# Feed-forward, SSD and S5 mixer, feed-forward block with RMS norms

A Trainium2 kernel in Tile, and a series of changes to it. Each change is traced through the code, then its result is given.

The kernel runs one model block on 1024 positions by 1024 features: a gated feed-forward, a mixer that joins an SSD branch and an S5 branch, a second feed-forward and a last norm. Activations lie with features on partitions in two halves of 512 positions, and large products use `F32R` high and low parts on TensorE. `wino_prep` and `wino` replace some of the mixer's input products by seven half-size ones, after six plain units have used `h` directly; the preparation then rewrites `h` and `rb` in place. `ssd_scan` walks eight chunks of 128 positions per group, carrying a state from chunk to chunk, while DRAM tiles hold intermediate results. Tile pools give slots by tag, and the dependencies between traced instructions order the engines and DMAs.

## The inputs

The reference program's inputs, by name, type and shape:

~~~text
x: float32 [1, 1024, 1024]
ffn1_norm: float32 [1, 1024]
ffn1_w_gate: float32 [1, 1024, 2816]
ffn1_w_up: float32 [1, 1024, 2816]
ffn1_w_down: float32 [1, 2816, 1024]
mix_norm: float32 [1, 1024]
w_in: float32 [1, 1024, 9248]
conv_w: float32 [1, 4, 4096]
conv_b: float32 [1, 4096]
s5_A_re: float32 [1, 64, 64]
s5_A_im: float32 [1, 64, 64]
s5_log_dt: float32 [1, 64]
s5_B_re: float32 [1, 64, 64, 16]
s5_B_im: float32 [1, 64, 64, 16]
s5_C_re: float32 [1, 64, 16, 64]
s5_C_im: float32 [1, 64, 16, 64]
s5_D: float32 [1, 1024]
s5_w_glu: float32 [1, 1024, 1024]
s5_b_glu: float32 [1, 1024]
ssd_A_log: float32 [1, 32]
ssd_dt_bias: float32 [1, 32]
ssd_D: float32 [1, 32]
ssd_norm: float32 [1, 2048]
w_proj_s5: float32 [1, 1024, 1024]
w_proj_ssd: float32 [1, 2048, 1024]
b_gate: float32 [1, 2048]
w_out: float32 [1, 1024, 1024]
ffn2_norm: float32 [1, 1024]
ffn2_w_gate: float32 [1, 1024, 2816]
ffn2_w_up: float32 [1, 1024, 2816]
ffn2_w_down: float32 [1, 2816, 1024]
final_norm: float32 [1024]
~~~

## The kernel

This version passes the check below. Parts that the changes do not touch are left out, as marked.

~~~python
from contextlib import ExitStack
import concourse.bass as bass
import concourse.tile as tile
from concourse import mybir
F32 = mybir.dt.float32
F32R = mybir.dt.float32r
I32 = mybir.dt.int32
AF = mybir.ActivationFunctionType
ALU = mybir.AluOpType
PSUM = bass.MemoryType.PSUM
DRAM = bass.MemoryType.DRAM
D = 1024
L = 1024
KT = 8
NH = 2
TW = 512
DFF = 2816
NF = DFF // 128
EPS = 1e-6
NG = 8
UPLAIN = 6
STH = 1
HELD = 4
DTJOB = 4
DTPRI = 800
FILL = 1, 1, 5, 1
S5T = 5
NPL1, NPL2 = 6, 1
NCH = 8
NCONST, NCP = 528, 272
# ... lines 31 to 37 left out
MAGIC = 12582912.0
U0, Z0, XS0, B0, C0, G0 = 0, 8, 24, 40, 48, 56
def bc(ap, n, axis):
    v = ap.unsqueeze(axis)
    s = list(v.shape)
    s[axis] = n
    return v.to_broadcast(s)
class Block:
    def __init__(self, tc, I, ctx):
        self.tc, self.nc, self.I, self.ctx = tc, tc.nc, I, ctx
        nc = self.nc
        pool = lambda name, bufs, **kw: ctx.enter_context(tc.tile_pool(name=name, bufs=bufs, reuse_waits="tile", **kw))
# ... lines 50 to 56 left out
        self.consts = cp.tile([128, NCP], F32, name="consts")
# ... lines 58 to 61 left out
        self.ones = cp.tile([128, 128], F32, name="ones")
        nc.gpsimd.memset(self.ones, 1.0)
        self.gains = cp.tile([128, 4 * KT], F32, name="gains")
        nc.scalar.dma_start(out=self.gains, in_=I["gains"])
        self.bgate = cp.tile([128, 16], F32, name="bgate")
        nc.scalar.dma_start(out=self.bgate, in_=I["bgate"])
        self.bglu = cp.tile([128, 8], F32, name="bglu")
# ... lines 69 to 71 left out
        self.magic = cp.tile([128, 8], I32, name="magic")
        nc.gpsimd.memset(self.magic, 0x5F3759DF)
    def nm(self, s):
        self.nname += 1
        return f"{s}_{self.nname}"
    def pool(self, name, bufs, **kw):
        return self.tc.tile_pool(name=name, bufs=bufs, reuse_waits="tile", **kw)
    def unit(self, src):
        nc = self.nc
        raw = self.wp.tile([128, 1024], F32, name=self.nm("wraw"), tag="raw", bufs=2)
        nc.sync.dma_start(out=raw, in_=src)
        res = []
        for i in range(2):
            r = raw[:, i * TW:(i + 1) * TW]
            hi = self.wp.tile([128, TW], F32R, name=self.nm("whi"), tag="whi", bufs=3)
            nc.scalar.copy(hi, r)
            lo = self.wp.tile([128, TW], F32R, name=self.nm("wlo"), tag="wlo", bufs=3)
            nc.vector.tensor_tensor(out=lo, in0=r, in1=hi.bitcast(F32), op=ALU.subtract)
            res.append((hi, lo))
        return res
# ... lines 92 to 96 left out
    def split(self, src, pool, tag, bufs=None):
        nc = self.nc
        kw = dict(bufs=bufs) if bufs else {}
        hi = pool.tile([128, TW], F32R, name=self.nm(tag + "h"), tag=tag + "h", **kw)
        nc.scalar.copy(hi, src)
        lo = pool.tile([128, TW], F32R, name=self.nm(tag + "l"), tag=tag + "l", **kw)
        nc.vector.tensor_tensor(out=lo, in0=src, in1=hi.bitcast(F32), op=ALU.subtract)
        return hi, lo
    def rstd_bcast(self, sums, n, rbs=None):
        nc, p = self.nc, self.np_
        w = 4 * len(sums)
        pst = self.psB.tile([128, w], F32, name=self.nm("pst"), tag="b")
        for i, parts in enumerate(sums):
            for t in range(4):
                for j, s in enumerate(parts):
                    nc.tensor.matmul(pst[:, 4 * i + t:4 * i + t + 1], lhsT=s[:, t * 128:(t + 1) * 128],
                                     rhs=self.ones[:, 0:1], start=(j == 0), stop=(j == len(parts) - 1))
        col = lambda nme, dt=F32: p.tile([128, 8], dt, name=self.nm(nme), tag=nme, bufs=2)[:, 0:w]
        v = col("nv")
        nc.vector.tensor_scalar(out=v, in0=pst, scalar1=1.0 / n, scalar2=EPS, op0=ALU.mult, op1=ALU.add)
        yi = col("nyi", I32)
        nc.vector.tensor_scalar(out=yi, in0=v.bitcast(I32), scalar1=1, scalar2=None, op0=ALU.logical_shift_right)
        nc.vector.tensor_tensor(out=yi, in0=self.magic[:, 0:w], in1=yi, op=ALU.subtract)
        y = yi.bitcast(F32)
        t1, nv = col("nt"), col("nhv")
        nc.vector.tensor_scalar(out=nv, in0=v, scalar1=-0.5, scalar2=None, op0=ALU.mult)
        for _ in range(3):
            nc.vector.tensor_tensor(out=t1, in0=y, in1=y, op=ALU.mult)
            nc.vector.tensor_tensor(out=t1, in0=t1, in1=nv, op=ALU.mult)
            nc.vector.scalar_tensor_tensor(out=y, in0=t1, scalar=1.5, in1=y, op0=ALU.add, op1=ALU.mult)
        out = []
        for i in range(len(sums)):
            dg = p.tile([128, TW], F32, name=self.nm("dg"), tag="ndg", bufs=2)
            self.tt(dg.rearrange("p (t i) -> p t i", t=4), bc(self.ident, 4, 1), bc(y[:, 4 * i:4 * i + 4], 128, 2),
                    ALU.mult)
            psr = self.psB.tile([128, TW], F32, name=self.nm("psr"), tag="b")
            nc.tensor.matmul(psr, lhsT=self.ones, rhs=dg, start=True, stop=True)
            rb = rbs[i] if rbs else p.tile([128, TW], F32, name=self.nm("rb"), tag="nrb", bufs=2)
            nc.scalar.copy(rb, psr)
            out.append(rb)
        return out
    def sumsq(self, sums, x, k):
        nc = self.nc
        if k in (0, KT - 1):
            sums.append(self.np_.tile([128, TW], F32, name=self.nm("ss"), tag="nss" if k == 0 else "nsl", bufs=2))
            nc.scalar.activation(sums[-1], x, AF.Square)
        else:
            sq = self.np_.tile([128, TW], F32, name=self.nm("sq"), tag="nsq", bufs=2)
            nc.scalar.activation(sq, x, AF.Square)
            self.tt(sums[0], sums[0], sq, ALU.add, nc.gpsimd)
    def norm(self, x, gidx, rp, by_half=False):
# ... lines 148 to 150 left out
        rb = [rp.tile([128, TW], F32, name=self.nm("rbm"), tag="rbm", bufs=2) for _ in range(NH)]
        def one(k, hf):
            gc = self.gains[:, gidx * KT + k:gidx * KT + k + 1]
            hi = self.hp.tile([128, TW], F32R, name=self.nm("hh"), tag="hh", bufs=16)
            nc.scalar.activation(hi, x[k][hf], AF.Copy, scale=gc)
            lo = self.hp.tile([128, TW], F32R, name=self.nm("hl"), tag="hl", bufs=16)
# ... lines 157 to 170 left out
    def lin(self, u, h, by_half=False):
        res = [self.psA.tile([128, TW], F32, name=self.nm("ps"), tag="a") for _ in range(NH)]
        for i, hf in [(i, hf) for hf in range(NH) for i in range(2)] if by_half else \
                [(i, hf) for i in range(2) for hf in range(NH)]:
            hi, lo = u[i]
            for k in range(4):
                c = slice(k * 128, (k + 1) * 128)
                kk = 4 * i + k
                self.mm3(res[hf], hi[:, c], lo[:, c], h[hf][kk][0], h[hf][kk][1], kk == 0, kk == KT - 1)
        return res
    def down(self, src, act, by_half=False):
        for hfs in ([(0,), (1,)] if by_half else [(0, 1)]):
            for i in range(2):
                for j, (hi, lo) in enumerate(self.unit(src[i])):
                    for m in range(4 * i + 2 * j, 4 * i + 2 * j + 2):
                        for hf in hfs:
                            ps = self.psA.tile([128, TW], F32, name=self.nm("pd"), tag="a")
# ... lines 188 to 191 left out
    def wino_prep(self, h, rb, tp, pool, keep=None):
        G, A, S, M = self.nc.gpsimd, ALU.add, ALU.subtract, ALU.mult
        self.ops = {"B11": h[0][:4], "B21": h[0][4:], "B22": h[1][4:], "T4": h[1][:4], "T1": [], "T2": [], "T3": []}
        ops = self.ops
        p2 = [tp.tile([128, TW], F32, name=self.nm("p2"), tag="p2", bufs=2) for _ in range(NH)]
        for hf in range(NH):
            self.ts(p2[hf].bitcast(I32), rb[hf].bitcast(I32), 0x7F800000, ALU.bitwise_and)
        b21s = []
        for k in range(4):
            q = []
            for i, hf in ((0, 1), (0, 0), (1, 1), (1, 0)):
                hi, lo = h[hf][k + 4 * i]
                t = tp.tile([128, TW], F32, name=self.nm("tb"), tag=f"tb{i}{hf}", bufs=1 if (i, hf) != (1, 0) else 4)
                self.tt(t, hi.bitcast(F32), lo.bitcast(F32), A, G)
                self.tt(t, t, p2[hf], M)
                q.append(t)
            b12, b11, b22, b21 = q
            self.tt(b11, b12, b11, S, G)
            ops["T1"].append(self.split(b11, pool, "t", bufs=12))
            self.tt(b12, b22, b12, S, G)
            ops["T3"].append(self.split(b12, pool, "t", bufs=12))
            self.tt(b22, b22, b11, S, G)
            ops["T2"].append(self.split(b22, pool, "t", bufs=12))
            self.tt(b21, b22, b21, S, G)
            b21s.append(b21)
            yield
        n = 0
        for name in ("B11", "B12", "B21", "T4", "B22"):
            if name == "B12" and keep is None:
                continue
            for k, (hi, lo) in enumerate(ops["T4" if name == "B12" else name]):
                if name == "T4":
                    self.nc.scalar.copy(hi, b21s[k])
                    self.tt(lo, b21s[k], hi.bitcast(F32), S)
                    continue
                for j, t in enumerate((hi, lo)):
                    self.tt(t, t.bitcast(F32), p2[name in ("B12", "B22")], M, G if n % 2 else None)
                    n += 1
                    if name == "B12":
                        self.nc.sync.dma_start(out=keep[k, j], in_=t.bitcast(F32))
        for r in rb:
            self.ts(r.bitcast(I32), r.bitcast(I32), 0x007FFFFF, ALU.bitwise_and, 0x3F800000, ALU.bitwise_or)
    def wsplit(self, src):
        hi = self.wp.tile([128, TW], F32R, name=self.nm("whi"), tag="whi", bufs=3)
        self.nc.scalar.copy(hi, src)
        lo = self.wp.tile([128, TW], F32R, name=self.nm("wlo"), tag="wlo", bufs=3)
        self.tt(lo, src, hi.bitcast(F32), ALU.subtract)
        return hi, lo
    def wino(self, src, ops, fp, cbufs=8):
        nc, G = self.nc, self.nc.gpsimd
        A, S = ALU.add, ALU.subtract
        raw = []
        for i in range(2):
            r = self.wp.tile([128, 1024], F32, name=self.nm("wraw"), tag="raw", bufs=2)
            nc.sync.dma_start(out=r, in_=src[i])
            raw += [r[:, 0:TW], r[:, TW:2 * TW]]
        a11, a12, a21, a22 = raw
        s1, s2, s3 = (fp.tile([128, TW], F32, name=self.nm("ws"), tag="ws", bufs=3) for _ in range(3))
        self.tt(s1, a21, a22, A, G)
        self.tt(s2, s1, a11, S, G)
        self.tt(s3, a11, a21, S, G)
        tmp = lambda: fp.tile([128, TW], F32, name=self.nm("ct"), tag="ct", bufs=cbufs)
        def prod(w, b):
            ps = self.psA.tile([128, TW], F32, name=self.nm("pw"), tag="a")
            hi, lo = w
            for k in range(4):
                c = slice(k * 128, (k + 1) * 128)
                self.mm3(ps, hi[:, c], lo[:, c], ops[b][k][0], ops[b][k][1], k == 0, k == 3)
            return ps
        p = prod(self.wsplit(a11), "B11")
        c11 = tmp()
        nc.scalar.copy(c11, p)
        yield None
        p = prod(self.wsplit(s2), "T2")
        c12 = tmp()
        self.tt(c12, p, c11, A)
        yield None
        p = prod(self.wsplit(a12), "B21")
        self.tt(c11, p, c11, A)
        yield 0, 0, c11
        self.tt(s2, a12, s2, S, G)
        p = prod(self.wsplit(s3), "T3")
        c21 = tmp()
        self.tt(c21, p, c12, A)
        yield None
        p = prod(self.wsplit(s1), "T1")
        c22 = tmp()
        self.tt(c22, p, c21, A)
        yield 1, 1, c22
        self.tt(c12, p, c12, A)
        p = prod(self.wsplit(a22), "T4")
        self.tt(c21, c21, p, S)
        yield 1, 0, c21
        p = prod(self.wsplit(s2), "B22")
        self.tt(c12, p, c12, A)
        yield 0, 1, c12
    def silu(self, s, pg, rb):
        self.tt(s, pg, rb, ALU.mult)
        self.nc.scalar.activation(s, s, AF.Silu)
        self.tt(s, s, rb, ALU.mult)
    def ffn_chunk(self, c, x, h, rb, pre, fp, tp, step, w0=None):
        nc = self.nc
        M = ALU.mult
        src = [self.I[pre + s][2 * c:2 * c + 2] for s in ("gate", "up")]
        act = [[None] * 2 for _ in range(NH)]
        for ft in range(2):
            sil = []
            for hf, pg in enumerate(self.lin(w0 if w0 and ft == 0 else self.unit(src[0][ft]), h, w0 and ft == 0)):
                s = tp.tile([128, TW], F32, name=self.nm("sil"), tag="sil", bufs=2)
# ... lines 301 to 313 left out
    def ffn_wino(self, chunks, x, rb, pre, fp, tp):
        nc = self.nc
        M = ALU.mult
# ... lines 317 to 332 left out
    def ffn(self, x, h, rb, pre, nplain, after, side=None, w0=None):
        NC = NF // 2
        with self.pool("f" + pre, 1) as fp:
# ... lines 336 to 342 left out
            with self.pool("wt" + pre, 1) as wt:
# ... lines 344 to 349 left out
                with self.pool("na" + pre, 1) as self.np_:
                    return after()
    def ts(self, out, x, s1, op0, s2=None, op1=None, eng=None):
        kw = dict(op1=op1) if op1 is not None else {}
        (eng or self.nc.vector).tensor_scalar(out=out, in0=x, scalar1=s1, scalar2=s2, op0=op0, **kw)
    def tt(self, out, a, b, op, eng=None):
        (eng or self.nc.vector).tensor_tensor(out=out, in0=a, in1=b, op=op)
    def stt(self, out, a, s, b, op0, op1):
        self.nc.vector.scalar_tensor_tensor(out=out, in0=a, scalar=s, in1=b, op0=op0, op1=op1)
    def exp(self, tmp, out, x):
        M, A, S = ALU.mult, ALU.add, ALU.subtract
        n = x.shape[1]
        t, k, q = (tmp(c, n) for c in ("et", "ek", "eq"))
        bi = tmp("eb", n, I32)
        self.ts(t, x, -104.0, ALU.max, 89.0, ALU.min)
        self.ts(k, t, LOG2E, M, MAGIC, A)
        self.ts(k, k, MAGIC, S)
        self.stt(t, k, -LN2HI, t, M, A)
        self.stt(t, k, -LN2LO, t, M, A)
        self.ts(q, t, 1.0 / 5040, M)
        for c in (1 / 720, 1 / 120, 1 / 24, 1 / 6, 0.5, 1.0):
            self.stt(q, q, c, t, A, M)
        self.ts(t, k, 0.5, M, MAGIC, A)
        self.ts(t, t, MAGIC, S)
        self.tt(k, k, t, S)
        self.ts(bi, t, 127.0, A, 8388608.0, M)
        self.stt(q, q, 1.0, bi.bitcast(F32), A, M)
        self.ts(bi, k, 127.0, A, 8388608.0, M)
        self.tt(out, q, bi.bitcast(F32), M)
    def mix_consts(self, cp):
        nc, I = self.nc, self.I
        self.convw = cp.tile([128, 160], F32, name="convw")
        nc.sync.dma_start(out=self.convw, in_=I["convw"])
        self.ssdn = cp.tile([128, 16], F32, name="ssdn")
        nc.sync.dma_start(out=self.ssdn, in_=I["ssdn"])
        self.dhead = cp.tile([128, 16], F32, name="dhead")
        nc.sync.dma_start(out=self.dhead, in_=I["dhead"])
        nc.vector.tensor_scalar(out=self.dhead, in0=self.dhead, scalar1=0.5, scalar2=None, op0=ALU.mult)
        cm = cp.tile([128, 4, 256], F32, name="cm")
        nc.sync.dma_start(out=cm, in_=self.cmD)
        self.dth, self.acum, self.dec, self.de = (cm[:, i] for i in range(4))
    def ssd_dt_in(self, h, rb, tp):
        nc, I = self.nc, self.I
        wd = self.wp.tile([128, 2 * TW], F32, name="wdt", tag="raw", bufs=2)[:, 0:256]
        nc.sync.dma_start(out=wd, in_=I["wdt"])
        whi = self.wp.tile([128, TW], F32R, name="wdth", tag="whi", bufs=3)[:, 0:256]
        nc.scalar.copy(whi, wd)
        wlo = self.wp.tile([128, TW], F32R, name="wdtl", tag="wlo", bufs=3)[:, 0:256]
        self.tt(wlo, wd, whi.bitcast(F32), ALU.subtract)
        dtT = []
        for hf in range(NH):
            ps = self.psA.tile([128, TW], F32, name=self.nm("psdt"), tag="a")
            for k in range(KT):
                c = slice(k * 32, (k + 1) * 32)
                self.mm3(ps[0:32, :], whi[:, c], wlo[:, c], h[hf][k][0], h[hf][k][1], k == 0, k == KT - 1)
            t = tp.tile([32, TW], F32, name=self.nm("dtT"), tag="ue", bufs=2)
            self.tt(t, ps[0:32, :], rb[hf][0:32, :], ALU.mult)
            nc.sync.dma_start(out=self.dtD[hf], in_=t)
    def ssd_dt(self, cp):
        nc, I = self.nc, self.I
        M, A, S = ALU.mult, ALU.add, ALU.subtract
        n = NCH * 32
        size = lambda nme: 512 if nme in ("dtT", "et", "ek", "eq", "eb") else 288 if nme == "spe" else 256
        self.tmp = tmp = lambda nme, n=512, dt=F32: cp.tile([128, size(nme)], dt, name=self.nm(nme), tag=nme,
# ... lines 414 to 422 left out
        pt = self.psB.tile([128, TW], F32, name=self.nm("pt"), tag="b")
# ... lines 424 to 442 left out
        q = tmp("spq", n)
        self.ts(q, d, 2.0 / 17, M)
        for c in (15, 13, 11, 9, 7, 5, 3):
            self.stt(q, q, 2.0 / c, d, A, M)
        self.stt(q, q, 2.0, e, A, M)
        self.stt(v, v, 0.0, q, ALU.max, A)
        self.dth = cp.tile([128, n], F32, name="dth")
        self.ts(self.dth, v, 0.5, M)
        self.tt(r3(v), r3(v), bc(aneg, NCH, 1), M)
        pc = self.psB.tile([128, TW], F32, name=self.nm("pc"), tag="b")
        nc.tensor.matmul(pc[:, 0:n], lhsT=self.tri, rhs=v, start=True, stop=True)
        nc.tensor.matmul(pc[:, n:2 * n], lhsT=self.ones, rhs=v, start=True, stop=True)
        pd = self.psB.tile([128, TW], F32, name=self.nm("pcd"), tag="b")
        nc.tensor.matmul(pd[:, 0:n], lhsT=suf, rhs=v, start=True, stop=True)
        nc.tensor.matmul(pd[:, n:2 * n], lhsT=tric, rhs=v, start=True, stop=True)
        self.acum = cp.tile([128, n], F32, name="acum")
        nc.scalar.copy(self.acum, pd[:, n:2 * n])
        def rows(src, name):
            pa = self.psB.tile([128, TW], F32, name=self.nm("pa"), tag="b")
            for i in range(2):
                nc.tensor.transpose(pa[:, i * 128:(i + 1) * 128], src[:, i * 128:(i + 1) * 128], self.ident)
            at = tmp("acT", 256)
            nc.scalar.copy(at, pa[:, 0:256])
            dst = self.dr.tile([NCH * NG, 512], F32, name=name)
            for i in range(2):
                nc.scalar.dma_start(out=dst[i * 32:(i + 1) * 32, :].rearrange("a (h j) -> (a h) j", h=4),
                                    in_=at[:, i * 128:(i + 1) * 128])
            return dst
        self.acD = rows(self.acum, "acD")
        dec3 = cp.tile([128, 3 * n], F32, name="dec3")
        nc.scalar.copy(dec3[:, 0:2 * n], pc)
        nc.scalar.copy(dec3[:, 2 * n:3 * n], pd[:, 0:n])
        ea, self.dec, self.de = (dec3[:, i * n:(i + 1) * n] for i in range(3))
        self.exp(tmp, dec3[:, 0:2 * n], dec3[:, 0:2 * n])
        self.exp(tmp, self.de, self.de)
        self.cmD = self.dr.tile([128, 4, n], F32, name="cmD")
        for i, t in enumerate((self.dth, self.acum)):
            nc.sync.dma_start(out=self.cmD[:, i], in_=t)
        nc.sync.dma_start(out=self.cmD[:, 2:4], in_=dec3[:, n:3 * n].rearrange("p (a b) -> p a b", a=2))
        self.eaD = rows(ea, "eaD")
    def ssd_conv(self, g, key, hf, src, prev, sp, tail=False):
        nc = self.nc
        M, A = ALU.mult, ALU.add
        t = {"x0": 2 * g, "x1": 2 * g + 1, "B": 16 + g, "C": 24 + g}[key]
        cw = [self.convw[:, t * 5 + i:t * 5 + i + 1] for i in range(5)]
        xp = sp.tile([128, TW + 3], F32, name=self.nm("xp"), tag="xp", bufs=2)
        if hf == 0:
            nc.gpsimd.memset(xp[:, 0:3], 0.0)
        else:
            nc.scalar.copy(xp[:, 0:3], prev)
        self.tt(xp[:, 3:TW + 3], src, self.rb[hf], M)
        v = sp.tile([128, TW], F32, name=self.nm("xbc"), tag="xbc" + key, bufs=4 if key[0] == "x" else 3)
        nc.scalar.activation(v, xp[:, 3:TW + 3], AF.Identity, scale=cw[3], bias=cw[4])
        for i in range(3):
            self.stt(v, xp[:, i:i + TW], cw[i], v, M, A)
        th = sp.tile([128, TW], F32, name=self.nm("th"), tag="th", bufs=STH)
        nc.scalar.activation(th, v, AF.Tanh, scale=0.5)
        self.stt(v, th, 1.0, v, A, M)
        if hf == 0 and tail:
            prev = sp.tile([128, 3], F32, name=self.nm("tail"), tag="tail", bufs=2)
            nc.scalar.copy(prev, xp[:, TW:TW + 3])
            return v, prev
        return v, xp[:, TW:TW + 3]
    def ssd_in(self, g, h, sp):
        out = {}
        for key, u in (("x0", XS0 + 2 * g), ("x1", XS0 + 2 * g + 1), ("B", B0 + g), ("C", C0 + g)):
            w = self.unit(self.I["w_in"][u])
            xp, res = None, []
            for hf, ps in enumerate(self.lin(w, h)):
                v, xp = self.ssd_conv(g, key, hf, ps, xp, sp)
                res.append(v)
# ... lines 514 to 527 left out
    def ssd_scan(self, g, xb, sp):
        nc, pe = self.nc, self.nc.tensor
        M, A, S = ALU.mult, ALU.add, ALU.subtract
        st = None
        for c in range(NCH):
            hf, o = c // 4, (c % 4) * 128
            sl = slice(o, o + 128)
            x0, x1, Bt, Ct = (xb[k][hf] for k in ("x0", "x1", "B", "C"))
            col = slice(c * 32 + 4 * g, c * 32 + 4 * g + 4)
            h4 = lambda a: a.rearrange("p (h i) -> p h i", h=4)
            e = sp.tile([128, 512], F32, name=self.nm("e"), tag="e", bufs=2)
            nc.sync.dma_start(out=e, in_=self.acD[c * NG + g:c * NG + g + 1, :].to_broadcast([128, 512]))
            self.tt(h4(e), bc(self.acum[:, col], 128, 2), h4(e), S, eng=nc.gpsimd)
            nc.scalar.activation(e, e, AF.Relu)
            nc.scalar.activation(e, e, AF.Exp, scale=-1.0)
            T = self.psB.tile([128, TW], F32, name=self.nm("T"), tag="b")
            pe.matmul(T[:, 384:512], lhsT=Bt[:, sl], rhs=Ct[:, sl], start=True, stop=True)
            pe.transpose(T[:, 0:128], x0[:, sl], self.ident)
            pe.transpose(T[:, 128:256], x1[:, sl], self.ident)
            pe.transpose(T[:, 256:384], Bt[:, sl], self.ident)
            cb = sp.tile([128, 128], F32, name=self.nm("cb"), tag="cb", bufs=2)
            self.stt(cb, T[:, 384:512], 0.25, self.tri, M, M)
            xdt = sp.tile([128, 256], F32, name=self.nm("xdt"), tag="xdt", bufs=2)
            self.tt(h4(xdt), h4(T[:, 0:256]), bc(self.dth[:, col], 64, 2), M)
            self.tt(h4(e), h4(e), bc(cb, 4, 1), M)
            Y = self.psB.tile([128, TW], F32, name=self.nm("Y"), tag="b")
            if c:
                for i in range(2):
                    pe.matmul(Y[:, 256 + i * 128:384 + i * 128], lhsT=st[:, i * 128:(i + 1) * 128], rhs=Ct[:, sl],
                              start=True, stop=True)
            if c < NCH - 1:
                bt = sp.tile([128, 128], F32, name=self.nm("bt"), tag="bt", bufs=2)
                nc.scalar.activation(bt, T[:, 256:384], AF.Copy, scale=0.5)
                xw = sp.tile([128, 256], F32, name=self.nm("xw"), tag="xw", bufs=2)
                self.tt(h4(xw), h4(xdt), bc(self.de[:, col], 64, 2), M, eng=nc.gpsimd)
                pe.matmul(T[:, 0:256], lhsT=bt, rhs=xw, start=True, stop=True)
                new = sp.tile([128, 256], F32, name=self.nm("st"), tag="st", bufs=2)
                if c == 0:
                    nc.scalar.copy(new, T[:, 0:256])
                else:
                    self.tt(h4(new), h4(st), bc(self.dec[:, col], 64, 2), M, eng=nc.gpsimd)
                    self.tt(new, T[:, 0:256], new, A)
                st = new
            for hh in range(4):
                i, r = hh // 2, slice(hh % 2 * 64, hh % 2 * 64 + 64)
                pe.matmul(Y[r, i * 128:(i + 1) * 128], lhsT=xdt[:, hh * 64:(hh + 1) * 64],
                          rhs=e[:, hh * 128:(hh + 1) * 128], start=True, stop=True)
            if c:
                y = sp.tile([128, 256], F32, name=self.nm("y"), tag="y", bufs=2)
                for r in range(2):
                    nc.sync.dma_start(
                        out=y[r * 64:(r + 1) * 64].rearrange("p (i j) -> p i j", i=2),
                        in_=self.eaD[c * NG + g:c * NG + g + 1, :].rearrange("a (i r j) -> a r i j", i=2, r=2)[:, r]
                        .to_broadcast([64, 2, 128]))
                self.stt(y, Y[:, 256:512], 0.5, y, M, M)
            for i, xt in enumerate((x0, x1)):
                self.stt(xt[:, sl], xt[:, sl], self.dhead[:, 2 * g + i:2 * g + i + 1], Y[:, i * 128:(i + 1) * 128], M, A)
                if c:
                    self.tt(xt[:, sl], xt[:, sl], y[:, i * 128:(i + 1) * 128], A, eng=nc.gpsimd)
    def ssd_z(self, g):
        out = [[None] * 2 for _ in range(NH)]
        for hf in range(NH):
            for i in range(2):
                z = self.spB.tile([128, TW], F32, name=self.nm("z"), tag="z", bufs=4)
                self.nc.sync.dma_start(out=z, in_=self.zD[2 * g + i, hf])
                out[hf][i] = z
        return out
    def ssd_y(self, g, z, xb, sp):
        nc = self.nc
        M, A, S = ALU.mult, ALU.add, ALU.subtract
        out = [[None] * 2 for _ in range(NH)]
        for hf in range(NH):
            for i in range(2):
                ft = 2 * g + i
                gcol = self.ssdn[:, ft:ft + 1]
                zz = z[hf][i]
                self.stt(zz, zz, 0.5, xb["x%d" % i][hf], M, M)
                sq = sp.tile([128, TW], F32, name=self.nm("sq"), tag="th", bufs=STH)
                nc.scalar.activation(sq, zz, AF.Square)
                self.tt(self.sss[hf], self.sss[hf], sq, A, eng=nc.gpsimd)
                hi = self.spB.tile([128, TW], F32R, name=self.nm("yh"), tag="yh", bufs=4)
                nc.scalar.activation(hi, zz, AF.Copy, scale=gcol)
                lo = self.spB.tile([128, TW], F32R, name=self.nm("yl"), tag="yl", bufs=4)
                self.stt(lo, zz, gcol, hi.bitcast(F32), M, S)
                out[hf][i] = (hi, lo)
        return out
    def ssd_proj(self, g, y, acc, ap):
        nc = self.nc
        for m, hf, ps in self.down(self.I["w_pssd"][2 * g:2 * g + 2], y):
            if g == 0:
                acc[m][hf] = ap.tile([128, TW], F32, name=self.nm("acc"), tag="acc")
                nc.scalar.copy(acc[m][hf], ps)
            else:
                self.tt(acc[m][hf], ps, acc[m][hf], ALU.add)
    def ssd(self, h, xb, acc, sp, ap):
        nc = self.nc
        self.sss = []
        for hf in range(NH):
            s = ap.tile([128, TW], F32, name=f"sss{hf}", bufs=1)
            nc.gpsimd.memset(s, 0.0)
            self.sss.append(s)
        for g in range(NG):
            z = self.ssd_z(g)
            nxt = self.ssd_in(g + 1, h, sp) if g + 1 < NG else self.glu(sp)
            if g:
                with self.tc.high_priority(2000):
                    self.ssd_scan(g, xb, sp)
            y = self.ssd_y(g, z, xb, sp)
            if g == NG - 1:
                out = self.glu_out(sp)
            self.ssd_proj(g, y, acc, ap)
            xb = nxt
        return out
    def cmul(self, p, outr, outi, ar, ai, br, bi, shape, eng=None, tag="cm", neg=False):
        M, A, S = ALU.mult, ALU.add, ALU.subtract
        n = 1
        for v in shape[1:]:
            n *= v
        names = "abc"[:len(shape) - 1]
        def tmp():
            t = p.tile([128, n], F32, name=self.nm(tag), tag=tag, bufs=3)
            if len(names) == 1:
                return t
            pat = "p (" + " ".join(names) + ") -> p " + " ".join(names)
            return t.rearrange(pat, **{c: v for c, v in zip(names, shape[1:])})
        t1, t2, t3 = tmp(), tmp(), tmp()
        self.tt(t1, ai, bi, M, eng)
        self.tt(t2, ar, br, M, eng)
        self.tt(t3, ar, bi, M, eng)
        t4 = tmp()
        self.tt(outr, t2, t1, S, eng)
        self.tt(t4, ai, br, M, eng)
        if neg:
            self.ts(t4, t4, -1.0, M, eng=eng)
            self.tt(outi, t4, t3, S, eng)
        else:
            self.tt(outi, t3, t4, A, eng)
    def s5_params(self, p, p2):
        nc, I, pe = self.nc, self.I, self.nc.tensor
        M, A, S = ALU.mult, ALU.add, ALU.subtract
        G = nc.gpsimd
        col = lambda nme: p.tile([128, 32], F32, name=nme)
        par = p.tile([128, 96], F32, name="s5par")
# ... lines 671 to 673 left out
        tmp = lambda nme, n, dt=F32: p.tile([128, 32], dt, name=self.nm(nme), tag=nme, bufs=1)
# ... lines 675 to 699 left out
        pwr, pwi = (p.tile([128, 32, 9], F32, name=n) for n in ("pwr", "pwi"))
        pdr, pdi = (p.tile([128, 32, 8], F32, name=n) for n in ("pdr", "pdi"))
# ... lines 702 to 728 left out
        rr, ri = (p.tile([128, 10, 32], F32, name=n) for n in ("s5rr", "s5ri"))
# ... lines 730 to 744 left out
        self.m8D = self.dr.tile([128, 32], F32, name="m8D")
        nc.scalar.dma_start(out=self.m8D, in_=mag)
        dsk = p.tile([128, 8], F32, name="s5dsk")
        nc.scalar.dma_start(out=dsk, in_=I["s5D"])
        bbds = [[p.tile([128, 4, 2, 16], F32, name=f"bbd{j}{i}") for i in range(2)] for j in range(2)]
        kpad = p.tile([128, 256], F32, name="kpad")
        for b in bbds[0] + bbds[1] + [kpad]:
            G.memset(b, 0.0)
        self.winD = self.dr.tile([8, 128, 2, 512], F32, name="winD")
        self.woD = self.dr.tile([8, 128, 2, 4, 128], F32, name="woD")
        self.kD = self.dr.tile([8, 128, 256], F32, name="kD")
        self.eD = self.dr.tile([8, 128, 2, 512], F32, name="eD")
        def build(ft):
            pr = slice(4 * ft, 4 * ft + 4)
            BC = p2.tile([128, 4, 4, 16], F32, name=self.nm("BC"), tag="BC", bufs=1)
# ... lines 760 to 762 left out
            bb = p2.tile([128, 2, 4, 16], F32, name=self.nm("bb"), tag="bb", bufs=2)
            self.cmul(p2, bb[:, 0], bb[:, 1], bc(cr[:, pr], 16, 2), bc(ci[:, pr], 16, 2), Br, Bi, [128, 4, 16], G, "cb")
            win = p2.tile([128, 2, 4, 8, 16], F32, name=self.nm("win"), tag="win", bufs=2)
# ... lines 766 to 768 left out
            wc = p2.tile([128, 2, 4, 9, 16], F32, name=self.nm("wc"), tag="wc", bufs=2)
# ... lines 770 to 777 left out
            E = p2.tile([128, 2, 4, 128], F32, name=self.nm("E"), tag="E", bufs=2)
# ... lines 779 to 787 left out
        def store(ft, win, wc, bbd):
            wt = p2.tile([128, 2, 512], F32, name=self.nm("wt"), tag="wt", bufs=1)
            for i in range(2):
                ps = self.psB.tile([128, TW], F32, name=self.nm("pw"), tag="b")
# ... lines 792 to 795 left out
            pk = self.psB.tile([128, TW], F32, name=self.nm("pk"), tag="b")
# ... lines 797 to 809 left out
    def s5_load(self, ft, p):
        nc = self.nc
        win = p.tile([128, 2, 512], F32, name=self.nm("win"), tag="win", bufs=1)
        nc.sync.dma_start(out=win, in_=self.winD[ft])
        K = p.tile([128, 8, 128], F32, name=self.nm("K"), tag="K", bufs=1)
# ... lines 815 to 821 left out
        E = p.tile([128, 2, 512], F32, name=self.nm("E"), tag="E", bufs=1)
        nc.sync.dma_start(out=E, in_=self.eD[ft])
        uT = p.tile([128, L], F32, name=self.nm("uT"), tag="uT", bufs=1)
        nc.sync.dma_start(out=uT, in_=self.uD[ft])
        return win, K, wo, E, uT
    def s5_consts(self, p):
        nc = self.nc
        self.wo = p.tile([128, 2, 4, 256], F32, name="wo")
        nc.gpsimd.memset(self.wo, 0.0)
        self.mask01 = p.tile([128, 128], F32, name="mask01")
        nc.gpsimd.memset(self.mask01, 1.0)
        nc.gpsimd.memset(self.mask01[:, 0:1], 0.0)
        self.m8 = p.tile([128, 32], F32, name="m8")
        nc.sync.dma_start(out=self.m8, in_=self.m8D)
    def s5_scan(self, ft, recs, p):
        nc, pe = self.nc, self.nc.tensor
        M, A, S = ALU.mult, ALU.add, ALU.subtract
        win, K, wo, E, uT = recs
        us = uT.rearrange("p (c j) -> p j c", j=8)
        uc = p.tile([128, L], F32, name=self.nm("uc"), tag="uc", bufs=2)
        for b in range(2):
            ps = self.psB.tile([128, TW], F32, name=self.nm("pu"), tag="b")
# ... lines 844 to 848 left out
        U = p.tile([128, 8, 128], F32, name=self.nm("U"), tag="U", bufs=1)
        for b in range(2):
            ps = self.psB.tile([128, TW], F32, name=self.nm("pv"), tag="b")
# ... lines 852 to 857 left out
        for i in range(2):
            ps = self.psB.tile([128, TW], F32, name=self.nm("psi"), tag="b")
# ... lines 860 to 865 left out
        tl = lambda: p.tile([128, TW], F32, name=self.nm("s5t"), tag="s5t", bufs=S5T)
# ... lines 867 to 881 left out
        for i in range(2):
            s = p.tile([128, TW], F32, name=self.nm("sp"), tag="s5s", bufs=2)
# ... lines 884 to 894 left out
        yc = p.tile([128, L], F32, name=self.nm("yc"), tag="uc", bufs=2)
        for b in range(2):
            ps = self.psB.tile([128, TW], F32, name=self.nm("py"), tag="b")
# ... lines 898 to 909 left out
        gt = p.tile([128, L], F32, name=self.nm("gt"), tag="uc", bufs=2)
        for b in range(2):
            ps = self.psB.tile([128, TW], F32, name=self.nm("pg"), tag="b")
# ... lines 913 to 917 left out
    def pre_phase(self, h, ctx, ctx2):
        nc, I = self.nc, self.I
        M, A = ALU.mult, ALU.add
        w = I["w_in"]
        rb = self.rb
        keep = self.dr.tile([4, 2, 128, TW], F32, name="keepD")
        self.uD = self.dr.tile([8, 128, L], F32, name="uD")
        self.zD = self.dr.tile([16, NH, 128, TW], F32, name="zD")
        self.thD = self.dr.tile([16, NH, 128, TW], F32, name="thD")
        self.dtD = self.dr.tile([NH, 32, TW], F32, name="dtD")
        wt = ctx.enter_context(self.pool("wtm", 1))
        with self.pool("tbm", 1) as tb, self.pool("ftm", 1) as fp:
            self.ssd_dt_in(h, rb, fp)
            gen = self.wino_prep(h, rb, tb, wt, keep)
            for u in range(UPLAIN):
                if u >= UPLAIN - 4:
                    next(gen)
                for hf, ps in enumerate(self.lin(self.unit(w[U0 + u]), h)):
                    t = fp.tile([128, TW], F32, name=self.nm("ue"), tag="ue", bufs=2)
                    self.tt(t, ps, rb[hf], M)
                    nc.sync.dma_start(out=self.uD[u, :, hf * TW:(hf + 1) * TW], in_=t)
            for _ in gen:
                pass
        def job(wx, kind, u, cbufs):
            u0 = {"u": U0, "z": Z0, "g": G0}[kind] + u
            for res in self.wino(w[u0:u0 + 2], self.ops, wx, cbufs):
                if res is None:
                    yield
                    continue
                i, hf, c = res
                self.tt(c, c, rb[hf], M)
                if kind == "u":
                    nc.sync.dma_start(out=self.uD[u + i, :, hf * TW:(hf + 1) * TW], in_=c)
                elif kind == "z":
                    th = wx.tile([128, TW], F32, name=self.nm("th"), tag="th", bufs=1)
                    nc.scalar.activation(th, c, AF.Tanh, scale=0.5)
                    self.stt(c, th, 1.0, c, A, M)
                    nc.sync.dma_start(out=self.zD[u + i, hf], in_=c)
                else:
                    nc.scalar.activation(c, c, AF.Tanh, scale=0.5, bias=self.bgate[:, u + i:u + i + 1])
                    nc.scalar.dma_start(out=self.thD[u + i, hf], in_=c)
                yield
# ... lines 960 to 992 left out
    def glu(self, p):
        nc = self.nc
        M, A, S = ALU.mult, ALU.add, ALU.subtract
        g = [[None] * KT for _ in range(NH)]
        for k in range(KT):
            raw = self.wp.tile([128, L], F32, name=self.nm("graw"), tag="raw", bufs=2)
            nc.sync.dma_start(out=raw, in_=self.gD[k])
            for hf in range(NH):
                g[hf][k] = self.split(raw[:, hf * TW:(hf + 1) * TW], self.hp, "h")
        self.yD = self.dr.tile([KT, 128, L], F32, name="yD")
        for m in range(KT):
            w = self.unit(self.I["w_glu"][m])
            for hf, ps in enumerate(self.lin(w, g)):
                th = p.tile([128, TW], F32, name=self.nm("gl"), tag="xbcx0", bufs=4)
                nc.scalar.activation(th, ps, AF.Tanh, scale=0.5, bias=self.bglu[:, m:m + 1])
                gg = p.tile([128, TW], F32, name=self.nm("gg"), tag="xbcx1", bufs=4)
                self.tt(gg, g[hf][m][0].bitcast(F32), g[hf][m][1].bitcast(F32), A, nc.gpsimd)
                self.stt(th, th, 1.0, gg, A, M)
                nc.sync.dma_start(out=self.yD[m, :, hf * TW:(hf + 1) * TW], in_=th)
    def glu_out(self, p):
        M, S = ALU.mult, ALU.subtract
        y = [[None] * KT for _ in range(NH)]
        for k in range(KT):
            for hf in range(NH):
                r = p.tile([128, TW], F32, name=self.nm("yraw"), tag=("xbcB", "xbcC")[hf], bufs=3)
                self.nc.sync.dma_start(out=r, in_=self.yD[k, :, hf * TW:(hf + 1) * TW])
                hi = self.hp.tile([128, TW], F32R, name=self.nm("ysh"), tag="hh")
                self.nc.scalar.activation(hi, r, AF.Copy, scale=0.5)
                lo = self.hp.tile([128, TW], F32R, name=self.nm("ysl"), tag="hl")
                self.stt(lo, r, 0.5, hi.bitcast(F32), M, S)
                y[hf][k] = (hi, lo)
        return y
    def merge(self, y, acc, p, mp, ap):
        nc = self.nc
        M, A, S = ALU.mult, ALU.add, ALU.subtract
        out = [[None] * KT for _ in range(NH)]
        for m in range(KT):
            w = self.unit(self.I["w_ps5"][m])
            for hf, ps in enumerate(self.lin(w, y)):
                t, t1 = (p.tile([128, TW], F32, name=self.nm("mt"), tag="mt%d" % i, bufs=3) for i in range(2))
                nc.sync.dma_start(out=t, in_=self.thD[m, hf])
                nc.sync.dma_start(out=t1, in_=self.thD[8 + m, hf])
                self.stt(t, t, 1.0, ps, A, M)
                a = acc[m][hf]
                self.tt(a, a, self.sss[hf], M)
                self.stt(a, t1, 1.0, a, A, M)
                self.tt(t, t, a, A, nc.gpsimd)
                hi = ap.tile([128, TW], F32R, name=self.nm("mh"), tag="acc")
                nc.scalar.activation(hi, t, AF.Copy, scale=0.5)
                lo = mp.tile([128, TW], F32R, name=self.nm("ml"), tag="ml", bufs=16)
                self.stt(lo, t, 0.5, hi.bitcast(F32), M, S)
                out[hf][m] = (hi, lo)
        return out
    def block(self, out):
        nc, I = self.nc, self.I
        def xtiles(p, src):
            x = [[p.tile([128, TW], F32, name=self.nm("x"), tag=f"x{m}{hf}") for hf in range(NH)] for m in range(KT)]
            for hf in range(NH):
                for m in range(KT):
                    nc.sync.dma_start(out=x[m][hf], in_=src[m, hf])
            return x
        self.dr = self.ctx.enter_context(self.tc.tile_pool(name="dr", bufs=1, space=DRAM))
        xD = self.dr.tile([KT, NH, 128, TW], F32, name="xD")
        self.gD = self.dr.tile([KT, 128, L], F32, name="gD")
        rbp = self.ctx.enter_context(self.pool("rbp", 1))
        self.hp = self.ctx.enter_context(self.pool("hp", 16))
        with self.pool("x1", 1, side="right") as xp:
            w0 = self.unit(I["f1gate"][0])
            x = xtiles(xp, I["x"])
            with self.pool("n1", 1) as self.np_:
                h, rb = self.norm(x, 0, rbp, by_half=True)
            h, self.rb = self.ffn(x, h, rb, "f1", NPL1, lambda: self.norm(x, 1, rbp), self.s5_params, w0)
            for m in range(KT):
                for hf in range(NH):
                    nc.scalar.dma_start(out=xD[m, hf], in_=x[m][hf])
        acc = [[None] * NH for _ in range(KT)]
        with ExitStack() as mid:
            with ExitStack() as side:
                with ExitStack() as ctx:
                    xb, sp = self.pre_phase(h, ctx, side)
                ap = mid.enter_context(self.pool("acc", 16))
                with self.pool("spB", 2) as self.spB:
                    y = self.ssd(h, xb, acc, sp, ap)
            f2 = self.ctx.enter_context(self.pool("f2", 1, side="right"))
            with self.pool("nrm", 1) as self.np_:
                self.rstd_bcast([[s] for s in self.sss], 2 * D, self.sss)
            mp = mid.enter_context(self.pool("mp", 16, side="right"))
            with self.pool("gp", 2) as gp:
                mg = self.merge(y, acc, gp, mp, ap)
            x = xtiles(f2, xD)
            with self.pool("n3", 1) as self.np_:
                for m in range(KT):
                    for hf, ps in enumerate(self.lin(self.unit(I["w_out"][m]), mg)):
                        self.tt(x[m][hf], ps, x[m][hf], ALU.add)
                h, rb = self.norm(x, 2, rbp)
        self.ffn(x, h, rb, "f2", NPL2, lambda: self.last_norm(x, out))
    def last_norm(self, x, out):
        nc, G = self.nc, self.nc.gpsimd
        for hf in range(NH):
            ss = []
            on_pool = (0, 2, 4, 5, 6) if hf == 0 else (1, 4)
            gain = lambda m: self.gains[:, 3 * KT + m:3 * KT + m + 1]
            for m in range(KT):
# ... lines 1096 to 1107 left out
def lay_cols(v):
    import numpy as np
    v = np.asarray(v)
    return np.ascontiguousarray(v.reshape(-1, 128).T)
# ... lines 1112 to 1166 left out
def kernel(**inputs):
# ... lines 1168 to 1173 left out
    for name, arr in ins.items():
        arrays[f"in_{name}"] = arr
        aps[name] = nc.dram_tensor(f"in_{name}", arr.shape, mybir.dt.from_np(arr.dtype), kind="ExternalInput").ap()
    out = nc.dram_tensor("out_0", (KT, NH, 128, TW), F32, kind="ExternalOutput").ap()
# ... lines 1178 to 1184 left out
~~~

## The check

Each version is built for the chip and then run in the instruction-level simulator with its race detector on. The run must end, and the outputs must be finite and agree with the reference within bounds. A version can fail by a data race (a PSUM bank conflict among them), a semaphore race, a deadlock, NaN or inf, wrong values, a read of memory that it has not written, or a refusal by the build. The simulator fills memory that was never written with NaN and refuses most reads of bytes that still belong to an earlier tile. Tile gives a tile its slot at its first write; tiles of one tag take their slots in the order in which the code first writes them, while other ready work may be reordered; a deadlock over slots is found when the kernel is built.

## Change 1, to the kernel above

~~~diff
--- before.py
+++ after.py
@@ -385,9 +385,9 @@
         self.dhead = cp.tile([128, 16], F32, name="dhead")
         nc.sync.dma_start(out=self.dhead, in_=I["dhead"])
         nc.vector.tensor_scalar(out=self.dhead, in0=self.dhead, scalar1=0.5, scalar2=None, op0=ALU.mult)
-        cm = cp.tile([128, 4, 256], F32, name="cm")
+        cm = cp.tile([128, 5, 256], F32, name="cm")
         nc.sync.dma_start(out=cm, in_=self.cmD)
-        self.dth, self.acum, self.dec, self.de = (cm[:, i] for i in range(4))
+        self.dth, self.acum, self.ea, self.dec, self.de = (cm[:, i] for i in range(5))
     def ssd_dt_in(self, h, rb, tp):
         nc, I = self.nc, self.I
         wd = self.wp.tile([128, 2 * TW], F32, name="wdt", tag="raw", bufs=2)[:, 0:256]
@@ -472,14 +472,14 @@
         dec3 = cp.tile([128, 3 * n], F32, name="dec3")
         nc.scalar.copy(dec3[:, 0:2 * n], pc)
         nc.scalar.copy(dec3[:, 2 * n:3 * n], pd[:, 0:n])
-        ea, self.dec, self.de = (dec3[:, i * n:(i + 1) * n] for i in range(3))
+        self.ea, self.dec, self.de = (dec3[:, i * n:(i + 1) * n] for i in range(3))
         self.exp(tmp, dec3[:, 0:2 * n], dec3[:, 0:2 * n])
         self.exp(tmp, self.de, self.de)
-        self.cmD = self.dr.tile([128, 4, n], F32, name="cmD")
+        self.ts(self.ea, self.ea, 0.5, M)
+        self.cmD = self.dr.tile([128, 5, n], F32, name="cmD")
         for i, t in enumerate((self.dth, self.acum)):
             nc.sync.dma_start(out=self.cmD[:, i], in_=t)
-        nc.sync.dma_start(out=self.cmD[:, 2:4], in_=dec3[:, n:3 * n].rearrange("p (a b) -> p a b", a=2))
-        self.eaD = rows(ea, "eaD")
+        nc.sync.dma_start(out=self.cmD[:, 2:5], in_=dec3.rearrange("p (a b) -> p a b", a=3))
     def ssd_conv(self, g, key, hf, src, prev, sp, tail=False):
         nc = self.nc
         M, A = ALU.mult, ALU.add
@@ -551,39 +551,36 @@
             self.tt(h4(xdt), h4(T[:, 0:256]), bc(self.dth[:, col], 64, 2), M)
             self.tt(h4(e), h4(e), bc(cb, 4, 1), M)
             Y = self.psB.tile([128, TW], F32, name=self.nm("Y"), tag="b")
+            for hh in range(4):
+                q = slice(hh * 64, (hh + 1) * 64)
+                pe.matmul(Y[:, q], lhsT=e[:, hh * 128:(hh + 1) * 128], rhs=xdt[:, q], start=True, stop=True)
             if c:
-                for i in range(2):
-                    pe.matmul(Y[:, 256 + i * 128:384 + i * 128], lhsT=st[:, i * 128:(i + 1) * 128], rhs=Ct[:, sl],
-                              start=True, stop=True)
+                pe.matmul(Y[:, 256:512], lhsT=Ct[:, sl], rhs=st, start=True, stop=True)
+            Z = self.psB.tile([128, TW], F32, name=self.nm("Z"), tag="b")
             if c < NCH - 1:
                 bt = sp.tile([128, 128], F32, name=self.nm("bt"), tag="bt", bufs=2)
                 nc.scalar.activation(bt, T[:, 256:384], AF.Copy, scale=0.5)
                 xw = sp.tile([128, 256], F32, name=self.nm("xw"), tag="xw", bufs=2)
                 self.tt(h4(xw), h4(xdt), bc(self.de[:, col], 64, 2), M, eng=nc.gpsimd)
-                pe.matmul(T[:, 0:256], lhsT=bt, rhs=xw, start=True, stop=True)
+                pe.matmul(Z[:, 0:256], lhsT=bt, rhs=xw, start=True, stop=True)
                 new = sp.tile([128, 256], F32, name=self.nm("st"), tag="st", bufs=2)
                 if c == 0:
-                    nc.scalar.copy(new, T[:, 0:256])
+                    nc.scalar.copy(new, Z[:, 0:256])
                 else:
                     self.tt(h4(new), h4(st), bc(self.dec[:, col], 64, 2), M, eng=nc.gpsimd)
-                    self.tt(new, T[:, 0:256], new, A)
+                    self.tt(new, Z[:, 0:256], new, A)
+            y = sp.tile([128, 256], F32, name=self.nm("y"), tag="y", bufs=2)
+            if c:
+                self.tt(h4(y), h4(Y[:, 256:512]), bc(self.ea[:, col], 64, 2), M)
+                self.tt(y, Y[:, 0:256], y, A)
+            else:
+                nc.scalar.copy(y, Y[:, 0:256])
+            for i, xt in enumerate((x0, x1)):
+                pe.transpose(Z[:, 256 + i * 128:384 + i * 128], y[:, i * 128:(i + 1) * 128], self.ident)
+                self.stt(xt[:, sl], xt[:, sl], self.dhead[:, 2 * g + i:2 * g + i + 1],
+                         Z[:, 256 + i * 128:384 + i * 128], M, A)
+            if c < NCH - 1:
                 st = new
-            for hh in range(4):
-                i, r = hh // 2, slice(hh % 2 * 64, hh % 2 * 64 + 64)
-                pe.matmul(Y[r, i * 128:(i + 1) * 128], lhsT=xdt[:, hh * 64:(hh + 1) * 64],
-                          rhs=e[:, hh * 128:(hh + 1) * 128], start=True, stop=True)
-            if c:
-                y = sp.tile([128, 256], F32, name=self.nm("y"), tag="y", bufs=2)
-                for r in range(2):
-                    nc.sync.dma_start(
-                        out=y[r * 64:(r + 1) * 64].rearrange("p (i j) -> p i j", i=2),
-                        in_=self.eaD[c * NG + g:c * NG + g + 1, :].rearrange("a (i r j) -> a r i j", i=2, r=2)[:, r]
-                        .to_broadcast([64, 2, 128]))
-                self.stt(y, Y[:, 256:512], 0.5, y, M, M)
-            for i, xt in enumerate((x0, x1)):
-                self.stt(xt[:, sl], xt[:, sl], self.dhead[:, 2 * g + i:2 * g + i + 1], Y[:, i * 128:(i + 1) * 128], M, A)
-                if c:
-                    self.tt(xt[:, sl], xt[:, sl], y[:, i * 128:(i + 1) * 128], A, eng=nc.gpsimd)
     def ssd_z(self, g):
         out = [[None] * 2 for _ in range(NH)]
         for hf in range(NH):
~~~

The change makes `ssd_scan` compute its output with positions on partitions, scale its state term by `self.ea` (now kept in `cmD`), and transpose the output back through a new PSUM tile `Z`. Two things are to be checked: whether `T`, `Y` and `Z` under tag `b` can always get slots in the order of their first writes, and whether `cmD`, `cm` and `dec3` agree on section order and the 0.5 factor.

In each of the eight chunks `T` is first written by the `Bt`/`Ct` matmul, `Y` by the `lhsT=e` matmuls, and `Z` by the `lhsT=bt` matmul, or by a transpose when `c` is 7. `T` is read for `cb`, `xdt` and `bt`, which take nothing from this chunk's `Y` or `Z`. `Y` takes `e`, `xdt`, `Ct` and the earlier chunk's `st`, and is read only to make `y`. `Z` is read for `new` and the `xt` updates. Each tile is released by work that needs only tiles first written no later than itself, so no circle closes even with one slot.

`dec3` holds `ea`, `dec` and `de`, 256 columns each. They go to `cmD[:, 2:5]` behind `dth` and `acum`, and `cm` is unpacked as `self.dth, self.acum, self.ea, self.dec, self.de`. `self.ts(self.ea, self.ea, 0.5, M)` follows both `exp` calls and precedes that copy. The product of `Y[:, 256:512]` with `self.ea[:, col]` has no 0.5 of its own, so the doubled `Ct` is halved exactly once.

Verdict: it passes the check.

Result: the version passed the check.

## Change 2, to the kernel above

~~~diff
--- before.py
+++ after.py
@@ -551,10 +551,12 @@
             self.tt(h4(xdt), h4(T[:, 0:256]), bc(self.dth[:, col], 64, 2), M)
             self.tt(h4(e), h4(e), bc(cb, 4, 1), M)
             Y = self.psB.tile([128, TW], F32, name=self.nm("Y"), tag="b")
+            for hh in range(4):
+                q = slice(hh * 64, (hh + 1) * 64)
+                pe.matmul(Y[:, q], lhsT=e[:, hh * 128:(hh + 1) * 128], rhs=xdt[:, q], start=True, stop=True)
             if c:
-                for i in range(2):
-                    pe.matmul(Y[:, 256 + i * 128:384 + i * 128], lhsT=st[:, i * 128:(i + 1) * 128], rhs=Ct[:, sl],
-                              start=True, stop=True)
+                pe.matmul(Y[:, 256:512], lhsT=Ct[:, sl], rhs=st, start=True, stop=True)
+            Z = self.psB.tile([128, TW], F32, name=self.nm("Z"), tag="b")
             if c < NCH - 1:
                 bt = sp.tile([128, 128], F32, name=self.nm("bt"), tag="bt", bufs=2)
                 nc.scalar.activation(bt, T[:, 256:384], AF.Copy, scale=0.5)
~~~

The change has `ssd_scan` fill `Y` early with matmuls that swap operand roles, drops the old state matmuls, and adds a `Z` tile, leaving the rest of the chunk as it was. Two things are to be checked: whether `Y[:, 256:512]` has the axis order that the product with `y` expects, and whether `Y[:, 0:256]` holds what the `xt` updates need after the remaining `hh` loop.

`pe.matmul(Y[:, 256:512], lhsT=Ct[:, sl], rhs=st, start=True, stop=True)` puts the 128 positions of `Ct` on partitions and the 256 channels of `st` on columns, since the Trainium skill's TensorE page defines a matmul as `lhsT.T @ rhs`. `y` is loaded from `self.eaD` the other way round: row block `r`, column `i * 128 + j` holds head 2i + r's decay at position j.

`self.stt(y, Y[:, 256:512], 0.5, y, M, M)` therefore takes position p of channel i·128 + j and scales it by head 2i + p // 64's decay at position j. The last line adds that to `xt[:, sl]` at channel p, position j. All operands are 128 by 256, so nothing refuses them. Every 128 by 128 block enters transposed for `c` from 1 to 7.

`Y[:, 0:256]` is sound: the remaining `hh` loop overwrites it with `start=True`, two row halves by two column blocks. `Z` is never written and takes no slot. The state term is wrong from position 128 on.

Verdict: it gives wrong values.

Result: the version gave wrong values.

~~~text
output 0 (1, 1024, 1024): relative error 1.087e-01 (under 2e-2 is asked for); farthest at (0, 768, 195): -51.94453048706055 for 38.781761169433594
~~~

## Change 3, on top of change 1

~~~diff
--- before.py
+++ after.py
@@ -457,18 +457,15 @@
         nc.tensor.matmul(pd[:, n:2 * n], lhsT=tric, rhs=v, start=True, stop=True)
         self.acum = cp.tile([128, n], F32, name="acum")
         nc.scalar.copy(self.acum, pd[:, n:2 * n])
-        def rows(src, name):
-            pa = self.psB.tile([128, TW], F32, name=self.nm("pa"), tag="b")
-            for i in range(2):
-                nc.tensor.transpose(pa[:, i * 128:(i + 1) * 128], src[:, i * 128:(i + 1) * 128], self.ident)
-            at = tmp("acT", 256)
-            nc.scalar.copy(at, pa[:, 0:256])
-            dst = self.dr.tile([NCH * NG, 512], F32, name=name)
-            for i in range(2):
-                nc.scalar.dma_start(out=dst[i * 32:(i + 1) * 32, :].rearrange("a (h j) -> (a h) j", h=4),
-                                    in_=at[:, i * 128:(i + 1) * 128])
-            return dst
-        self.acD = rows(self.acum, "acD")
+        pa = self.psB.tile([128, TW], F32, name=self.nm("pa"), tag="b")
+        for i in range(2):
+            nc.tensor.transpose(pa[:, i * 128:(i + 1) * 128], self.acum[:, i * 128:(i + 1) * 128], self.ident)
+        at = tmp("acT", 256)
+        nc.scalar.copy(at, pa[:, 0:256])
+        self.acD = self.dr.tile([NCH * NG, 512], F32, name="acD")
+        for i in range(2):
+            nc.scalar.dma_start(out=self.acD[i * 32:(i + 1) * 32, :].rearrange("a (h j) -> (a h) j", h=4),
+                                in_=at[:, i * 128:(i + 1) * 128])
         dec3 = cp.tile([128, 3 * n], F32, name="dec3")
         nc.scalar.copy(dec3[:, 0:2 * n], pc)
         nc.scalar.copy(dec3[:, 2 * n:3 * n], pd[:, 0:n])
@@ -926,9 +923,8 @@
         with self.pool("tbm", 1) as tb, self.pool("ftm", 1) as fp:
             self.ssd_dt_in(h, rb, fp)
             gen = self.wino_prep(h, rb, tb, wt, keep)
+            next(gen)
             for u in range(UPLAIN):
-                if u >= UPLAIN - 4:
-                    next(gen)
                 for hf, ps in enumerate(self.lin(self.unit(w[U0 + u]), h)):
                     t = fp.tile([128, TW], F32, name=self.nm("ue"), tag="ue", bufs=2)
                     self.tt(t, ps, rb[hf], M)
~~~

The change inlines `rows` for `acD` and advances `wino_prep` once before the `UPLAIN` loop, leaving its remaining steps until after it. Two things are to be checked: whether every `lin` and `rb` read in the loop precedes the in-place rewriting of `h` and `rb` at the end of `wino_prep`, and whether the `tb`, `t` and `ue` tiles get their slots in the new order of first writes.

`wino_prep` yields once per pass of `for k in range(4)`. The single `next(gen)` runs the pass for k = 0 and stops. Up to the fourth yield the generator only reads `h`, summing `hi` and `lo` into `t`, and only reads `rb`, masking it into `p2`. The statements that write `hi`, `lo` and `r` stand behind that yield and are traced by `for _ in gen`, after all six units. Their writes wait for the reads traced earlier, so every `lin` and every product with `rb[hf]` sees the original values.

`tb01`, `tb00` and `tb11` have one slot each. Their last reads in a pass, the splits and the two subtractions into `b22` and `b21`, come before that pass's yield and need no unit. `tb10` has four slots for four kept `b21` tiles, and `th` and `tl` have twelve for three splits in four passes. `ue` has two slots, each freed by its DMA out to `dtD` or `uD`, which waits on nothing in `wino_prep`. No first write waits in a circle.

Verdict: it passes the check.

Result: the version passed the check.

## Change 4, on top of change 3

~~~diff
--- before.py
+++ after.py
@@ -923,8 +923,9 @@
         with self.pool("tbm", 1) as tb, self.pool("ftm", 1) as fp:
             self.ssd_dt_in(h, rb, fp)
             gen = self.wino_prep(h, rb, tb, wt, keep)
-            next(gen)
             for u in range(UPLAIN):
+                if u >= UPLAIN - 4:
+                    next(gen)
                 for hf, ps in enumerate(self.lin(self.unit(w[U0 + u]), h)):
                     t = fp.tile([128, TW], F32, name=self.nm("ue"), tag="ue", bufs=2)
                     self.tt(t, ps, rb[hf], M)
~~~

The change removes the single `next(gen)` before the `UPLAIN` loop and advances `wino_prep` at the start of each of the last four iterations. Two things are to be checked: whether those four calls stop at `wino_prep`'s yields with its in-place rewriting of `h` and `rb` still after the last `lin`, and whether the `tb` and `t` tiles find slots when interleaved with the units.

`UPLAIN` is 6, so `u >= UPLAIN - 4` holds for u = 2, 3, 4 and 5, which makes four calls. `wino_prep` has one yield in each of four passes, so the call at u = 5 returns at the fourth yield, in front of `n = 0`, and no call exhausts the generator. The last `lin` and its two products with `rb[hf]` are traced next. Only `for _ in gen` then reaches the writes to `hi`, `lo` and `r`. The four calls themselves read `h` into `t` and take `p2` from `rb`, so the units see unmodified operands.

A pass first writes one tile each of `tb01`, `tb00` and `tb11`, which have one slot each, and traces their last reads before it yields. For these slots the next pass waits only for those reads. `tb10` has four slots for the four entries of `b21s`, and `th` and `tl` have twelve for the 3 × 4 splits. The units between the passes use `raw`, `whi`, `wlo`, `a` and `ue`, whose readers need no `tb` or `t` tile, so interleaving closes no circle.

Verdict: it passes the check.

Result: the version passed the check.

## Change 5, on top of change 3

~~~diff
--- before.py
+++ after.py
@@ -20,8 +20,8 @@
 NG = 8
 UPLAIN = 6
 STH = 1
-HELD = 4
-DTJOB = 4
+HELD = 3
+DTJOB = 5
 DTPRI = 800
 FILL = 1, 1, 5, 1
 S5T = 5
@@ -489,7 +489,7 @@
             nc.scalar.copy(xp[:, 0:3], prev)
         self.tt(xp[:, 3:TW + 3], src, self.rb[hf], M)
         v = sp.tile([128, TW], F32, name=self.nm("xbc"), tag="xbc" + key, bufs=4 if key[0] == "x" else 3)
-        nc.scalar.activation(v, xp[:, 3:TW + 3], AF.Identity, scale=cw[3], bias=cw[4])
+        self.ts(v, xp[:, 3:TW + 3], cw[3], M, cw[4], A)
         for i in range(3):
             self.stt(v, xp[:, i:i + TW], cw[i], v, M, A)
         th = sp.tile([128, TW], F32, name=self.nm("th"), tag="th", bufs=STH)
@@ -627,11 +627,8 @@
                 with self.tc.high_priority(2000):
                     self.ssd_scan(g, xb, sp)
             y = self.ssd_y(g, z, xb, sp)
-            if g == NG - 1:
-                out = self.glu_out(sp)
             self.ssd_proj(g, y, acc, ap)
             xb = nxt
-        return out
     def cmul(self, p, outr, outi, ar, ai, br, bi, shape, eng=None, tag="cm", neg=False):
         M, A, S = ALU.mult, ALU.add, ALU.subtract
         n = 1
@@ -929,8 +926,7 @@
                     t = fp.tile([128, TW], F32, name=self.nm("ue"), tag="ue", bufs=2)
                     self.tt(t, ps, rb[hf], M)
                     nc.sync.dma_start(out=self.uD[u, :, hf * TW:(hf + 1) * TW], in_=t)
-            for _ in gen:
-                pass
+                next(gen, None)
         def job(wx, kind, u, cbufs):
             u0 = {"u": U0, "z": Z0, "g": G0}[kind] + u
             for res in self.wino(w[u0:u0 + 2], self.ops, wx, cbufs):
@@ -1002,22 +998,20 @@
                 self.tt(gg, g[hf][m][0].bitcast(F32), g[hf][m][1].bitcast(F32), A, nc.gpsimd)
                 self.stt(th, th, 1.0, gg, A, M)
                 nc.sync.dma_start(out=self.yD[m, :, hf * TW:(hf + 1) * TW], in_=th)
-    def glu_out(self, p):
-        M, S = ALU.mult, ALU.subtract
+    def merge(self, acc, p, mp, ap):
+        nc = self.nc
+        M, A, S = ALU.mult, ALU.add, ALU.subtract
         y = [[None] * KT for _ in range(NH)]
         for k in range(KT):
+            raw = self.wp.tile([128, L], F32, name=self.nm("yraw"), tag="raw", bufs=2)
+            nc.sync.dma_start(out=raw, in_=self.yD[k])
             for hf in range(NH):
-                r = p.tile([128, TW], F32, name=self.nm("yraw"), tag=("xbcB", "xbcC")[hf], bufs=3)
-                self.nc.sync.dma_start(out=r, in_=self.yD[k, :, hf * TW:(hf + 1) * TW])
+                r = raw[:, hf * TW:(hf + 1) * TW]
                 hi = self.hp.tile([128, TW], F32R, name=self.nm("ysh"), tag="hh")
-                self.nc.scalar.activation(hi, r, AF.Copy, scale=0.5)
+                nc.scalar.activation(hi, r, AF.Copy, scale=0.5)
                 lo = self.hp.tile([128, TW], F32R, name=self.nm("ysl"), tag="hl")
                 self.stt(lo, r, 0.5, hi.bitcast(F32), M, S)
                 y[hf][k] = (hi, lo)
-        return y
-    def merge(self, y, acc, p, mp, ap):
-        nc = self.nc
-        M, A, S = ALU.mult, ALU.add, ALU.subtract
         out = [[None] * KT for _ in range(NH)]
         for m in range(KT):
             w = self.unit(self.I["w_ps5"][m])
@@ -1065,13 +1059,13 @@
                     xb, sp = self.pre_phase(h, ctx, side)
                 ap = mid.enter_context(self.pool("acc", 16))
                 with self.pool("spB", 2) as self.spB:
-                    y = self.ssd(h, xb, acc, sp, ap)
+                    self.ssd(h, xb, acc, sp, ap)
             f2 = self.ctx.enter_context(self.pool("f2", 1, side="right"))
             with self.pool("nrm", 1) as self.np_:
                 self.rstd_bcast([[s] for s in self.sss], 2 * D, self.sss)
             mp = mid.enter_context(self.pool("mp", 16, side="right"))
             with self.pool("gp", 2) as gp:
-                mg = self.merge(y, acc, gp, mp, ap)
+                mg = self.merge(acc, gp, mp, ap)
             x = xtiles(f2, xD)
             with self.pool("n3", 1) as self.np_:
                 for m in range(KT):
~~~

The change alters `HELD` and `DTJOB`, moves the first convolution tap to the vector engine, folds `glu_out` into `merge`, and advances `wino_prep` after every plain unit. Two things are to be checked: whether `merge`'s `raw`, `hh` and `hl` tiles get slots and read a finished `yD`, and whether every plain unit's `lin` and `rb` product precedes `wino_prep`'s in-place rewriting of `h` and `rb`.

`merge` writes KT × NH = 16 `hh` and 16 `hl` tiles into 16 slots each. The earlier holders are the sixteen `g` pairs of `glu`, last read by `lin(w, g)` and `gg`, all traced before. Each `raw` tile is freed by four reads, and `yD` is read after `glu`'s traced writes. This place holds.

The `next(gen)` before the loop stops at the yield for k = 0. The `next(gen, None)` after u = 0, 1 and 2 stops at k = 1, 2 and 3. The call after u = 3 is the fifth, so it runs past the fourth yield and rewrites `h` and `rb`, while `lin` for u = 4 and 5 is still to come.

For `hf` 0 all of `h[0]` is scaled by `p2[0]` and `rb[0]` keeps only its mantissa, so the product survives. For `hf` 1, `h[1][:4]` is `ops["T4"]`, overwritten from `b21s`. Four of the eight `kk` terms then multiply a Winograd combination instead of the activations. Columns 512 to 1023 of `uD[4]` and `uD[5]` are wrong, and `s5_load` reads them.

Verdict: it gives wrong values.

Result: the version gave wrong values.

~~~text
output 0 (1, 1024, 1024): relative error 3.623e-02 (under 2e-2 is asked for); farthest at (0, 755, 307): -22.268728256225586 for -31.234268188476562
~~~
